# A change to a kernel

A Trainium2 kernel in raw Bass. Each change is traced through the code before it is run; then its result is given, and at the end why.

## The inputs

From the reference program:

~~~python
D_MODEL = 1024
BATCH = 1
SEQ = 2048
DEPTH = 1
DEC_BATCH = 8
DEC_SEQ = 4
PAST_LEN = 16384
PAGE_SIZE = 128
HG_WIDTH = D_MODEL // 2
HG_DK = 128
HG_DV = 128
HG_HEADS = HG_WIDTH // HG_DK
HG_CHUNK = 64
CM_WIDTH = D_MODEL - HG_WIDTH
CM_GROUPS = 4
CM_GROUP_DIM = CM_WIDTH // CM_GROUPS
CM_CHUNK = 128
IN_WIDTH = 4 * HG_WIDTH + 2 * CM_WIDTH
N_MEM = 256
X_HEADS = 4
X_HEAD_DIM = D_MODEL // X_HEADS
D_FF = 4 * D_MODEL
EPS = 1e-6
kernel_name = "hybrid_hgrn2_gmlp_memxattn_step"
_drawn_inputs = setup_inputs
def setup_inputs(seed: int = 0) -> dict:
    key = jax.random.key(seed)
    ks = jax.random.split(key, 32)
    def nrm(k, shape, scale):
        return jax.random.normal(k, shape, jnp.float32) * scale
    def gain(k, shape):
        return 1.0 + 0.02 * jax.random.normal(k, shape, jnp.float32)
    return {
        "x_prompt": nrm(ks[0], (BATCH, SEQ, D_MODEL), 1.0),
        "x_sample": nrm(ks[1], (DEC_BATCH, DEC_SEQ, D_MODEL), 1.0),
        "mem_prompt": nrm(ks[2], (BATCH, N_MEM, D_MODEL), 1.0),
        "state_hgrn": nrm(ks[3], (DEPTH, DEC_BATCH, HG_HEADS, HG_DK, HG_DV), 0.3),
        "cache_mem_k": nrm(ks[4], (DEPTH, DEC_BATCH, N_MEM, X_HEADS, X_HEAD_DIM), 1.0),
        "cache_mem_v": nrm(ks[5], (DEPTH, DEC_BATCH, N_MEM, X_HEADS, X_HEAD_DIM), 1.0),
        "lb_param": nrm(ks[6], (DEPTH + 1, HG_WIDTH), 0.5),
        "g_mix": gain(ks[7], (DEPTH, D_MODEL)),
        "w_in": nrm(ks[8], (DEPTH, D_MODEL, IN_WIDTH), D_MODEL ** -0.5),
        "hg_norm_g": gain(ks[9], (DEPTH, HG_WIDTH)),
        "ln_v_g": gain(ks[10], (DEPTH, CM_WIDTH)),
        "ln_v_b": nrm(ks[11], (DEPTH, CM_WIDTH), 0.02),
        "w_s": nrm(ks[12], (DEPTH, CM_GROUPS, CM_CHUNK, CM_CHUNK), CM_CHUNK ** -0.5),
        "b_s": gain(ks[13], (DEPTH, CM_GROUPS, CM_CHUNK)),
        "w_out": nrm(ks[14], (DEPTH, D_MODEL, D_MODEL), D_MODEL ** -0.5),
        "g_cross": gain(ks[15], (DEPTH, D_MODEL)),
        "g_mem": gain(ks[16], (DEPTH, D_MODEL)),
        "w_cq": nrm(ks[17], (DEPTH, D_MODEL, D_MODEL), D_MODEL ** -0.5),
        "w_ck": nrm(ks[18], (DEPTH, D_MODEL, D_MODEL), D_MODEL ** -0.5),
        "w_cv": nrm(ks[19], (DEPTH, D_MODEL, D_MODEL), D_MODEL ** -0.5),
        "w_co": nrm(ks[20], (DEPTH, D_MODEL, D_MODEL), D_MODEL ** -0.5),
        "g_mlp": gain(ks[21], (DEPTH, D_MODEL)),
        "w_up": nrm(ks[22], (DEPTH, D_MODEL, D_FF), D_MODEL ** -0.5),
        "w_down": nrm(ks[23], (DEPTH, D_FF, D_MODEL), D_FF ** -0.5),
        "g_final": gain(ks[24], (D_MODEL,)),
    }
def setup_inputs(seed=0):
    import zlib
    import numpy as np
    out = dict(_drawn_inputs(seed))
    spreads = {}
    factors = {'hg_norm_g': 8.0,
     'ln_v_g': 7.622,
     'ln_v_b': 7.611,
     'b_s': 6.128,
     'g_cross': 8.0,
     'g_mem': 2.848,
     'g_mlp': 3.258,
     'g_final': 8.174}
    for name, (base, spread) in spreads.items():
        noise = np.random.default_rng([zlib.crc32(name.encode()), seed]).standard_normal(out[name].shape)
        drawn = base * np.exp(spread * noise) if base else spread * noise
        out[name] = __import__('jax').numpy.asarray(drawn.astype(out[name].dtype))
    for name, factor in factors.items():
        out[name] = (out[name] * factor).astype(out[name].dtype)
    return out
~~~

## The kernel

This version passes the check below. Parts that the changes do not touch are left out, as marked.

~~~python
import concourse.bass as bass
from concourse import mybir
from contextlib import ExitStack
F32 = mybir.dt.float32
F32R = mybir.dt.float32r
ACT = mybir.ActivationFunctionType
ALU = mybir.AluOpType
AX = mybir.AxisListType
P = 128
D = 1024
KD = D // P
SEQ = 2048
# ... lines 13 to 15 left out
HG = 512
H = 4
# ... lines 18 to 21 left out
DB, DS = 8, 4
NS = DB * DS
EPS = 1e-6
# ... lines 25 to 27 left out
GROUP = 32
# ... lines 29 to 39 left out
SLV = 3
KV = 3
S_WEIGHTS = ([("zqf", "w_in", 0, 0), ("zig", "w_in", 0, D), ("zuv", "w_in", 0, 2 * D), ("wo", "w_out", 0, 0),
              ("cq", "w_cq", 0, 0), ("co", "w_co", 0, 0)]
             + [(f"up{j}", "w_up", 0, j * D) for j in range(4)] + [(f"dn{j}", "w_down", j * D, 0) for j in range(4)])
S_ORDER = [name for name, *_ in S_WEIGHTS]
# ... lines 46 to 65 left out
        self.sem, self.step, self.prime = sem, step, prime
# ... lines 67 to 76 left out
    def next(self):
        self.n += 1
        return self.n
# ... lines 80 to 92 left out
    for i, job in enumerate(mlp):
        if not last and job in (("dn", 6, 1), ("dn", 7, 1)):
# ... lines 95 to 120 left out
    def did(self, name):
        assert self.names[self.n] == name, (self.names[self.n], name)
        self.n += 1
        return self.sem
# ... lines 125 to 139 left out
def program(nc, I, O):
    jobs = Jobs()
    ctx = ExitStack()
    def sb(name, shape, dt=F32, stack=ctx):
        return stack.enter_context(nc.sbuf_tensor(name, shape, dt))
# ... lines 145 to 149 left out
    with ctx:
# ... lines 151 to 160 left out
        ident = sb("ident", [P, P])
# ... lines 162 to 164 left out
        hgg_row = sb("hgg_row", [P, HG])
# ... lines 166 to 170 left out
        gain = sb("gain", [P, D])
# ... lines 172 to 174 left out
        y0 = sb("y0", [P, 37])
        yt = sb("yt", [P, 37])
        rstd = sb("rstd", [P, 37])
# ... lines 178 to 184 stand in the diff
        a_lo = sb("a_lo", [P, KD, BT], F32R)
        with ExitStack() as z:
            sb("below_xs0", [P, 2 * D], F32, z)
            xs0 = sb("xs0", [NS, D], F32, z)
            xns0 = sb("xns0", [NS, D], F32, z)
        with ExitStack() as z:
            x = sb("x", [P, TT, D], F32, z)
        with ExitStack() as z:
# ... lines 193 to 198 left out
        with ExitStack() as z:
# ... lines 200 to 210 left out
            stats = sb("stats", [P, TT, 6], F32, z)
# ... lines 212 to 231 left out
        with ExitStack() as z:
# ... lines 233 to 237 left out
            wq = sb("wq", [P, 4, D], F32, z)
            sb("mem_nx", [P, 2, D], F32, z)
            wt_hi = [sb(f"wt_hi{i}", [P, KD, P], F32R, z) for i in range(2)]
            wt_lo = [sb(f"wt_lo{i}", [P, KD, P], F32R, z) for i in range(2)]
            mem_raw = [sb(f"mem_raw{i}", [P, 4, 512], F32, z) for i in range(2)]
            ws_raw = sb("ws_raw", [P, H, P], F32, z)
            lbp = sb("lbp", [P, 2, H], F32, z)
# ... lines 245 to 261 stand in the diff
            q_s = sb("q_s", [NS, D], F32, z)
            ca = sb("ca", [P, NM], F32, z)
            relu_s = [sb(f"relu_s{i}", [NS, 512], F32, z) for i in range(2)]
        with ExitStack() as z:
            sb("below_kts", [P, 10 * D], F32, z)
            kts = [sb(f"kts{i}", [P, KD, NM], F32, z) for i in range(2)]
        with ExitStack() as z:
# ... lines 269 to 275 stand in the diff
            below = sb("below_w_s", [P, 16936], F32, z)
            with ExitStack() as y:
                w_s = [sb(f"w_s{i}", [P, 4, D], F32, y) for i in range(2)]
# ... lines 279 to 289 stand in the diff
            with ExitStack() as y:
                sb("below_s_all", [P, 4 * D], F32, y)
                s_all = sb("s_all", [P, DB, NM], F32, y)
# ... lines 293 to 350 left out
        act_sem, dve_sem = sem("act_chain"), sem("dve_chain")
        s_consts_in, xs0_in, xs_in, gain_s_in, s0_in, vn_out, s_out_done = (
            sem(n) for n in ("s_consts_in", "xs0_in", "xs_in", "gain_s_in", "s0_in", "vn_out", "s_out_done"))
        w_s_in = [sem(f"w_s_in{i}") for i in range(2)]
        kv_in = [sem(f"kv_in{i}") for i in range(KV)]
        pe_s, act_s, dve_s = (Steps(sem(n), names) for n, names in (
            ("pe_steps", PE_STEPS), ("act_steps", ACT_STEPS), ("dve_steps", DVE_STEPS)))
        def step(name):
            steps, = (x for x in (pe_s, act_s, dve_s) if name in x.names)
            return steps.sem, steps.names.index(name) + 1
        def own_columns(m):
            return m[:, :, :, 0:DS]
        def of_request(m, k, b):
            return m[:, k].rearrange("p b s -> p (b s)")[:, b * NS:b * NS + NS]
# ... lines 365 to 367 left out
        SQ = slice(0, NS)
        def keys_part(ps, part):
            return ps[:, 2 * part:2 * part + 2, :].rearrange("p a (i m) -> p (a i) m", m=NM)
        def kv_loads(kind, r):
# ... lines 372 to 377 stand in the diff
        def done(pos, job):
            _, _, _, last, n = jobs.of[pos, job]
            if weight_tiles(job):
# ... lines 381 to 420 left out
        def feature_tiles(ps, width=P):
# ... lines 422 to 425 left out
        def _(sp):
# ... lines 427 to 477 left out
            def load_group(g):
                if g >= 3:
                    sp.wait_ge(mem_lo.sem, mem_lo.at(pos, g - 3 if g < 5 else g - 2))
                if g < 8:
                    r0, c0 = (g % 2) * 512, (g % 4 // 2) * 512
                    w = I["w_ck" if g < 4 else "w_cv"][0][r0:r0 + 512, c0:c0 + 512].rearrange("(k p) c -> p k c", p=P)
                    dst = raw_tiles(g)[:]
                else:
                    w = I["w_co"][0][(g - 8) * XD:(g - 7) * XD, :].rearrange("(k p) c -> p k c", p=P)
                    dst = raw_tiles(g)[:].rearrange("p (k a) c -> p k (a c)", k=2)
# ... lines 488 to 571 left out
            def load_product(name):
                _, w, row, col = S_WEIGHTS[S_ORDER.index(name)]
                for i in range(2):
                    sp.dma_start(w_s[i][:], I[w][0][row + 512 * i:row + 512 * i + 512, col:col + D].rearrange(
# ... lines 576 to 579 left out
                             ).then_inc(kv_in[b], 16)
            def load_gain_s(name):
                sp.dma_start(gain_s[:], I[name][0:1, :].broadcast_to([NS, D])).then_inc(gain_s_in, 16)
# ... lines 583 to 591 stand in the diff
                            sp.dma_start(w4[rows, g, :], I["w_s"][0, g, 0:DS, 0:DS].rearrange("t s -> s t")
                                         ).then_inc(s_consts_in, 16)
                        sp.dma_start(b4[rows, :], I["b_s"][0, :, 0:DS].rearrange("g t -> t g")
                                     ).then_inc(s_consts_in, 16)
                load_product("zqf")
            def sample_loads(pos, e):
                if pos == "first":
                    if e in (1, 2):
                        sp.wait_ge(*step(("zqf", "zig")[e - 1]))
                        load_product(("zig", "zuv")[e - 1])
                    if e == 3:
                        sp.wait_ge(*step("zuv"))
                        sp.dma_start(s0[:], I["state_hgrn"][0].rearrange("b h k v -> k b h v")).then_inc(s0_in, 16)
# ... lines 605 to 608 left out
                if pos == "second":
# ... lines 610 to 619 left out
                    if e == 6:
                        sp.wait_ge(*step(f"kt{DB - 1}"))
# ... lines 622 to 681 left out
        def _(pe):
# ... lines 683 to 736 left out
            def to_columns(name, ps, tiles):
                for i, t in enumerate(tiles):
                    m = nc.tensor.transpose(ps[:, i * NS:i * NS + NS], t, ident[0:NS, 0:NS])
                m.then_inc(pe_s.did(name), 1)
            def tiles_of(t, n=KD):
                return [t[:, k * P:k * P + P] for k in range(n)]
# ... lines 743 to 801 left out
            def within_chunk(pos, u):
# ... lines 803 to 807 left out
                for j in range(2):
                    keys, queries = kq[:, 0, c, 2 * p + j], kq[:, 1, c, 2 * p + j]
                    for l in range(LEVELS):
# ... lines 811 to 813 left out
                        for g in range(P // GROUP):
                            own = slice(g * GROUP, g * GROUP + GROUP)
                            if l < GROUP_LEVELS:
                                to = ps[own, 3, (2 * l + j) * GROUP:(2 * l + j + 1) * GROUP]
                                q = queries[:, own]
                                if l:
                                    to, q = (t.rearrange("p (n w) -> p n w", w=w)[:, :, w // 2:] for t in (to, q))
                            else:
# ... lines 822 to 824 left out
                                to, q = ps[own, 2, j * P + right.start:j * P + right.stop], queries[:, right]
# ... lines 826 to 935 left out
            def sample_products(pos, e, point):
# ... lines 937 to 944 left out
                def product(name, src=xt):
                    for i in range(2):
                        pe.wait_ge(w_s_in[i], 16 * (S_ORDER.index(name) + 1))
                    for k in range(KD):
                        for c in range(2):
                            rows = slice((2 * (k % 2) + c) * NS, (2 * (k % 2) + c + 1) * NS)
                            m = nc.tensor.matmul(ps[rows, 0, :], src[:, k, :], w_s[k // 4][:, k % 4, c * 512:c * 512 + 512],
                                                 start=(k < 2), stop=(k >= KD - 2))
                    m.then_inc(pe_s.did(name), 1)
                def keys_transposed(r):
                    b, n = kv_loads("k", r)
                    pe.wait_ge(kv_in[b], 16 * n)
                    for k in range(KD):
                        for t in range(MT):
                            m = nc.tensor.transpose(ps[:, k // 2, (k % 2) * NM + t * P:(k % 2) * NM + t * P + P],
# ... lines 960 to 970 stand in the diff
                        b, n = kv_loads("v", r)
                        pe.wait_ge(kv_in[b], 16 * n)
# ... lines 973 to 980 left out
                if (pos, e, point) == ("first", 1, "b"):
                    pe.wait_ge(*step("zfq"))
                    to_columns("zt", ps[:, 1, :], tiles_of(zfq[:, 0, :], H) + tiles_of(zfq[:, 1, :], H))
                if (pos, e, point) == ("first", 2, "a"):
                    product("zig")
                if (pos, e, point) == ("first", 2, "b"):
                    pe.wait_ge(*step("scaled"))
# ... lines 988 to 1010 stand in the diff
                        m = nc.tensor.matmul(ps[SQ, 1, g * P:g * P + P], ws_s[:, g].rearrange("p b t -> p (b t)"),
                                             vn_s[:, g * P:g * P + P], start=True, stop=True)
                    m.then_inc(pe_s.did("mix"), 1)
                if (pos, e, point) == ("first", 5, "a"):
                    pe.wait_ge(*step("kd_rows"))
                    pe.wait_ge(*step("vm"))
                    states(0)
                if (pos, e, point) == ("first", 5, "b"):
                    pe.wait_ge(*step("new0"))
# ... lines 1020 to 1026 stand in the diff
                if (pos, e, point) == ("second", 1, "b"):
                    pe.wait_ge(*step("xn2"))
                    to_columns("n2", ps[:, 1, :], tiles_of(xns))
# ... lines 1030 to 1032 left out
                if (pos, e, point) == ("second", 2, "b"):
                    pe.wait_ge(*step("q_rows"))
                    to_columns("qt", ps[:, 1, :], tiles_of(q_s))
                if pos == "second" and 3 <= e <= 6:
# ... lines 1037 to 1043 left out
                    if point == "c":
# ... lines 1045 to 1047 left out
                        for i in range(2):
                            for k in (0, 2, 4, 6, 1, 3, 5, 7):
                                rows = slice(k // 2 * NS, k // 2 * NS + NS)
# ... lines 1051 to 1076 left out
                if (pos, e) in ups:
# ... lines 1078 to 1081 left out
                    if point == "b":
                        pe.wait_ge(*step(f"sq{j}"))
# ... lines 1084 to 1090 left out
        def _(act):
            link = Links(act_sem)
            tables = nc.scalar.preload_act_table_set
            def rsqrt(pos, tag, n):
                tables("natural_log_exp_and_others")
                act.wait_ge(var_ready.sem, var_ready.at(pos, tag))
                c = slice(stat(tag), stat(tag) + n)
                nc.scalar.activation(lnv[:, c], var[:, c], ACT.Ln).then_inc(act_sem, 1)
                act.wait_ge(act_sem, link.next())
                nc.scalar.activation(y0[:, c], lnv[:, c], ACT.Exp, scale=-0.5).then_inc(rstd0_ready.sem, 1)
            def squares(tag, tiles, junk):
# ... lines 1102 to 1113 stand in the diff
                nc.scalar.activation(dst, src, ACT.Copy, scale=scale).then_inc(hi_ready.sem, 1)
            def n1_squares(pos, p):
                t = 2 * p
# ... lines 1117 to 1125 left out
            def split_hi(g):
# ... lines 1127 to 1129 left out
                nc.scalar.copy(ring_half(g)[:, :, 0, :], raw_tiles(g)[:]).then_inc(mem_hi.sem, 1)
            def rows_out(name, c):
# ... lines 1132 to 1134 left out
                nc.scalar.copy(kn[c][:], out_of(pos, (name, c))[:, 0:MT, :]).then_inc(evacuated_of(pos, (name, c)), 1)
# ... lines 1136 to 1184 left out
            def sample_scalar(pos, e):
                ps = half[other_half(pos, e)]
                if (pos, e) == ("first", 1):
# ... lines 1188 to 1192 left out
                    nc.scalar.activation(qq_s[:], zt[:, 1], ACT.Sigmoid).then_inc(act_s.did("sig"), 1)
                if (pos, e) == ("first", 2):
                    tables("natural_log_exp_and_others")
                    act.wait_ge(*step("sig"))
                    for h in range(H):
                        ins = nc.scalar.activation(bb_s[:, h, :], bb_s[:, h, :], ACT.Ln, scale=oml[:, h:h + 1],
                                                   bias=lb[:, h:h + 1])
                    ins.then_inc(act_s.did("logf"), 1)
                    act.wait_ge(*step("args"))
                    nc.scalar.activation(dec_s[:], dec_s[:], ACT.Abs).then_inc(act_sem, 1)
                    act.wait_ge(act_sem, link.next())
                    nc.scalar.activation(dec_s[:], dec_s[:], ACT.Exp, scale=-1.0).then_inc(act_s.did("decays"), 1)
                    tables("sigmoid_and_others")
# ... lines 1206 to 1212 stand in the diff
                    nc.scalar.activation(vn_s[:], vn_s[:], ACT.Gelu_apprx_tanh).then_inc(act_s.did("zv_gelu"), 1)
                    nc.scalar.activation(u_s[:], u_s[:], ACT.Gelu_apprx_tanh).then_inc(act_s.did("zu_gelu"), 1)
                    rsqrt_s("ln", 1, var_s, lnv_s, y0_s)
                    act.wait_ge(*step("vn"))
# ... lines 1217 to 1224 stand in the diff
                    act.wait_ge(vn_out, 16)
                if (pos, e) == ("second", 1):
                    rsqrt_s("n2", 1, var_s, lnv_s, y0_s)
                if pos == "second" and 3 <= e <= 6:
                    for i in range(2):
                        r = 2 * (e - 3) + i
                        act.wait_ge(*step(f"kt{r}"))
                        nc.scalar.copy(kts[i][:, 0:4, :], keys_part(ps, 0)).then_inc(act_s.did(f"kts{r}_0"), 1)
                    act.wait_ge(*step(f"sc{e - 3}"))
                    nc.scalar.copy(s_all[:, 2 * (e - 3):2 * (e - 3) + 2, :], ps[:, 0, :].rearrange("p (i m) -> p i m", m=NM)
                                   ).then_inc(act_s.did(f"s_rows{e - 3}"), 1)
                if (pos, e) == ("second", 7):
# ... lines 1237 to 1241 left out
                    ins.then_inc(act_s.did("p_exp"), 1)
                    act.wait_ge(*step("pt"))
                    nc.scalar.copy(p_t[:, 0:8, :], ps[:, 0:2, :].rearrange("p a (i c) -> p (a i) c", c=P)
                                   ).then_inc(act_s.did("pt_0"), 1)
                if (pos, e) == ("third", 1):
                    act.wait_ge(*step("pv0"))
                    nc.scalar.copy(ca[:], ps[:, 0, 0:XD]).then_inc(act_s.did("ca0"), 1)
# ... lines 1249 to 1254 left out
            def block_scalar(pos, b, last):
# ... lines 1256 to 1266 left out
                def unit_out(u):
# ... lines 1268 to 1278 left out
                    for j in range(2):
                        i = 2 * p + j
                        ins = nc.scalar.activation(osq[:, j, :], vv[:, c, i * P:i * P + P], ACT.Square,
                                                   accum_out=ss[:, 4 * c + i:4 * c + i + 1])
# ... lines 1283 to 1333 left out
                def exps(g, t):
                    act.wait_ge(max_ready.sem, max_ready.at(pos, g * TT + t))
                    ps = out_of(pos, ("sc", g))
                    for j in range(2):
                        h = 2 * g + j
                        ins = nc.scalar.activation(pp[:, t, h * NM:h * NM + NM], ps[:, t, j * NM:j * NM + NM], ACT.Exp,
                                                   scale=rstd[:, stat("n2") + t:stat("n2") + t + 1],
# ... lines 1341 to 1373 left out
        def _(dve):
# ... lines 1375 to 1419 left out
                    scaled_row("n1" + "ab"[p], i, xn[:, t + i, :], nx[i][:])
            def n1_lo(pos, p):
                dst, src = pair(pos, p, a_lo)
# ... lines 1423 to 1440 stand in the diff
                nc.vector.tensor_tensor_reduce(out=dst, in0=src, in1=src, scale=1.0, scalar=0.0, op0=ALU.mult, op1=ALU.add,
                                               accum_out=stats[0][SQ, 0:1]).then_inc(dve_sem, 1)
                dve.wait_ge(dve_sem, link.next())
                newton_s(tag, 1, 1.0 / D, stats)
                nc.vector.scalar_tensor_tensor(dst, src, stats[4][SQ, 0:1], g, ALU.mult, ALU.mult
                                               ).then_inc(dve_s.did(name), 1)
            def columns(job, name, ps, n=KD, dst=xt):
                dve.wait_ge(*step(job))
                nc.vector.tensor_copy(dst[:, 0:n, :], ps[:, 0:n * NS].rearrange(
                    "p (k s) -> p k s", s=NS)).then_inc(dve_s.did(name), 1)
            stats_s = (ss_s, var_s, y0_s, yt_s, rstd_s)
            def split_lo(g):
                dve.wait_ge(mem_hi.sem, mem_hi.at(pos, g))
                nc.vector.tensor_tensor(ring_half(g)[:, :, 1, :], raw_tiles(g)[:], ring_half(g)[:, :, 0, :].bitcast(F32),
                                        ALU.subtract).then_inc(mem_lo.sem, 1)
# ... lines 1456 to 1471 left out
            for g in range(1, P // GROUP):
                rows = slice(g * GROUP, g * GROUP + GROUP)
# ... lines 1474 to 1511 left out
            nc.vector.tensor_tensor(ws_t[:], half[1][:, 3, :].rearrange("p (g c) -> p g c", c=P),
                                    masks[:, 7:8, :].to_broadcast([P, H, P]), ALU.mult).then_inc(setup_ready, 1)
# ... lines 1514 to 1525 left out
            def quadrant(ps, c, p):
                return ps[(2 * p + c) * NS:(2 * p + c + 1) * NS, 0, :]
            def product_rows(job, ps, dst):
                dve.wait_ge(*step(job))
                for c in range(2):
                    ins = nc.vector.tensor_copy(dst[c], quadrant(ps, c, 0))
                ins.then_inc(dve_sem, 1)
                dve.wait_ge(dve_sem, link.next())
# ... lines 1534 to 1539 stand in the diff
                    for c in range(2):
                        col = slice(c * 512, c * 512 + 512)
                        ins = nc.vector.tensor_tensor(xs[:, col], quadrant(ps, c, p), xs[:, col], ALU.add)
# ... lines 1543 to 1545 left out
                ins.then_inc(dve_s.did(name), 1)
                dve.wait_ge(*step(name))
            def sample_vector(pos, e):
                ps = half[other_half(pos, e)]
                if (pos, e) == ("first", 1):
                    product_rows("zqf", ps, (zfq[:, 1, :], zfq[:, 0, :])).then_inc(dve_s.did("zfq"), 1)
# ... lines 1552 to 1554 left out
                    nc.vector.tensor_tensor(qq_s[:], qq_s[:], ps[:, 1, H * NS:2 * H * NS].rearrange(
                        "p (h s) -> p h s", s=NS), ALU.mult).then_inc(dve_s.did("qq"), 1)
                if (pos, e) == ("first", 2):
                    dve.wait_ge(*step("logf"))
                    lf = requests(bb_s[:])
                    for t in range(1, DS):
                        nc.vector.tensor_tensor(lf[:, :, t], lf[:, :, t], lf[:, :, t - 1], ALU.add).then_inc(dve_sem, 1)
                        dve.wait_ge(dve_sem, link.next())
                    for l in range(1, SLV):
                        w = 1 << l
                        src, dst = (t.rearrange("p h (n w) -> p (h n) w", w=w) for t in (bb_s[:], dec_s[:, l - 1]))
# ... lines 1566 to 1568 left out
                    nc.vector.tensor_tensor(requests(dec_s[:, SLV]), lf[:, :, DS - 1:DS].to_broadcast(
                        [P, H * DB, DS]), lf, ALU.subtract).then_inc(dve_s.did("args"), 1)
                    dve.wait_ge(*step("decays"))
                    for l in range(1, SLV):
                        w = 1 << l
                        v, k, q = (t.rearrange("p h (n w) -> p (h n) w", w=w) for t in (dec_s[:, l - 1], kk_s[:], qq_s[:]))
                        nc.vector.tensor_tensor(v[:, :, 0:w // 2], v[:, :, 0:w // 2], k[:, :, 0:w // 2], ALU.mult)
                        nc.vector.tensor_tensor(v[:, :, w // 2:w], v[:, :, w // 2:w], q[:, :, w // 2:w], ALU.mult)
                    for h in range(H):
# ... lines 1578 to 1591 stand in the diff
                    product_rows("zuv", ps, (u_s[:], vn_s[:])).then_inc(dve_s.did("zuv_rows"), 1)
                    nc.vector.memset(qe_m[:], 0.0).then_inc(dve_sem, 1)
# ... lines 1594 to 1610 stand in the diff
                    dve.wait_ge(dve_sem, link.next())
                    nc.vector.tensor_tensor(vn_s[:], vn_s[:], lnb_row[SQ, :], ALU.add).then_inc(dve_s.did("vn"), 1)
                    for h in range(H):
                        ins = nc.vector.tensor_tensor(qe_m[:, h, :, 0:DS],
                                                      dec_s[:, SLV - 1, h].rearrange("p (b t) -> p b t", t=DS),
                                                      qq_s[:, h].rearrange("p (b t) -> p b t", t=DS), ALU.mult)
# ... lines 1617 to 1628 stand in the diff
                        col = slice(g * P, g * P + P)
# ... lines 1630 to 1655 stand in the diff
                if (pos, e) == ("second", 1):
                    dve.wait_ge(xs_in, 16)
                    product_added("wo", "x_wo", ps)
                    dve.wait_ge(gain_s_in, 16)
                    norm_s("n2", "xn2", xs[:], xns[:], gain_s[:], stats_s)
                    columns("n2", "xt2", ps[:, 1, :])
                if (pos, e) == ("second", 2):
                    product_rows("cq", ps, (q_s[:, 0:512], q_s[:, 512:D])).then_inc(dve_s.did("q_rows"), 1)
                    columns("qt", "qt_cols", ps[:, 1, :])
                if pos == "second" and 3 <= e <= 6:
                    for i in range(2):
                        r = 2 * (e - 3) + i
                        dve.wait_ge(*step(f"kt{r}"))
                        nc.vector.tensor_copy(kts[i][:, 4:8, :], keys_part(ps, 1)).then_inc(dve_s.did(f"kts{r}_1"), 1)
                if (pos, e) == ("second", 7):
                    dve.wait_ge(*step(f"s_rows{DB // 2 - 1}"))
                    nc.vector.tensor_reduce(mx_s[:], s_all[:], AX.X, ALU.max, negate=True).then_inc(dve_sem, 1)
                    dve.wait_ge(dve_sem, link.next())
                    nc.vector.tensor_scalar(mx_s[:], mx_s[:], ATT_SCALE, None, ALU.mult).then_inc(dve_s.did("max"), 1)
# ... lines 1675 to 1677 left out
                    nc.vector.tensor_tensor(rinv_s[:], rinv_s[:], own[:], ALU.mult).then_inc(dve_sem, 1)
                    dve.wait_ge(dve_sem, link.next())
                    nc.vector.tensor_tensor(s_all[:], s_all[:], rinv_s[:, :, None].to_broadcast([P, DB, NM]), ALU.mult
                                            ).then_inc(dve_s.did("p_rows"), 1)
                    dve.wait_ge(*step("pt"))
                    nc.vector.tensor_copy(p_t[:, 8:16, :], ps[:, 2:4, :].rearrange("p a (i c) -> p (a i) c", c=P)
                                          ).then_inc(dve_s.did("pt_1"), 1)
                if pos == "third" and e in (2, 3):
                    dve.wait_ge(*step(f"pv{e - 1}"))
                    dve.wait_ge(*step("ca0" if e == 2 else "ca1"))
                    nc.vector.tensor_tensor(ca[:], ps[:, 0, 0:XD], ca[:], ALU.add).then_inc(dve_s.did(f"ca{e - 1}"), 1)
# ... lines 1689 to 1712 left out
            def block_vector(pos, last):
# ... lines 1714 to 1759 left out
                def mixed(t):
# ... lines 1761 to 1961 left out
    arrays, I = {}, {}
# ... lines 1963 to 1965 left out
        I[name] = nc.dram_tensor(f"in_{name}", a.shape, _mybir.dt.from_np(a.dtype), kind="ExternalInput").ap()
# ... lines 1967 to 1970 left out
~~~

## The check

Each version is built for the chip and then run in the instruction-level simulator with its race detector on. The run must end, and the outputs must be finite and agree with the reference within bounds. A version can fail by a data race, a semaphore race, a deadlock, NaN or inf, wrong values, a read of memory that it has not written, or a refusal by the build. The simulator fills memory that was never written with NaN and refuses most reads of bytes that still belong to an earlier tile.

## Change 1, to the kernel above

~~~diff
--- before.py
+++ after.py
@@ -178,7 +178,7 @@
         state = sb("state", [P, H, P])
         own = sb("own", [P, DB])
         tri_own = sb("tri_own", [NS, DB, DS])
-        masks_s = sb("masks_s", [NS, SLV, NS])
+        masks_s = sb("masks_s", [P, SLV, NS])
         w4 = sb("w4", [NS, H, DS])
         b4 = sb("b4", [NS, H])
         a_hi = sb("a_hi", [P, KD, BT], F32R)
@@ -245,17 +245,15 @@
             lbm = sb("lbm", [P, H], F32, z)
         with ExitStack() as z:
             sb("below_rows_s", [P, 10 * D], F32, z)
-            v_s, gate_s, u_s, vn_s = (sb(n, [NS, HG], F32, z) for n in ("v_s", "gate_s", "u_s", "vn_s"))
+            u_s, vn_s = (sb(n, [NS, HG], F32, z) for n in ("u_s", "vn_s"))
+            v_s, gate_s, kd_s, o_s = (sb(n, [P, P], F32, z) for n in ("v_s", "gate_s", "kd_s", "o_s"))
             zfq = sb("zfq", [NS, 2, HG], F32, z)
             kk_s, qq_s, bb_s = (sb(n, [P, H, NS], F32, z) for n in ("kk_s", "qq_s", "bb_s"))
             dec_s = sb("dec_s", [P, SLV + 1, H, NS], F32, z)
-            att_s = sb("att_s", [NS, H, NS], F32, z)
+            att_s = sb("att_s", [P, NS], F32, z)
         with ExitStack() as z:
-            sb("below_tmp_s", [P, 11 * D], F32, z)
-            tmp_s = sb("tmp_s", [NS, H, SLV, NS], F32, z)
-        with ExitStack() as z:
-            sb("below_kd_s", [P, 12 * D], F32, z)
-            kd_s, o_s = (sb(n, [NS, HG], F32, z) for n in ("kd_s", "o_s"))
+            sb("below_tmp_s", [P, 10 * D], F32, z)
+            tmp_s = sb("tmp_s", [P, SLV, NS], F32, z)
         with ExitStack() as z:
             sb("below_xns", [P, 10 * D], F32, z)
             xns = sb("xns", [NS, D], F32, z)
@@ -269,7 +267,7 @@
             sb("below_small_s", [P, 16696], F32, z)
             ws_s = sb("ws_s", [NS, H, DB, DS], F32, z)
             el_s = sb("el_s", [P, H, DB], F32, z)
-            ss_s, var_s, lnv_s, y0_s, yt_s, rstd_s = (sb(n, [NS, H], F32, z) for n in (
+            ss_s, var_s, lnv_s, y0_s, yt_s, rstd_s = (sb(n, [P, H], F32, z) for n in (
                 "ss_s", "var_s", "lnv_s", "y0_s", "yt_s", "rstd_s"))
             st_s, mx_s, sum_s, rinv_s = (sb(n, [P, DB], F32, z) for n in ("st_s", "mx_s", "sum_s", "rinv_s"))
         with ExitStack() as z:
@@ -279,11 +277,11 @@
                 xt = sb("xt", [P, KD, NS], F32, y)
             with ExitStack() as y:
                 s0 = sb("s0", [P, DB, H, P], F32, y)
-                vm = sb("vm", [NS, DB, HG], F32, y)
+                vm = sb("vm", [P, DB, P], F32, y)
             with ExitStack() as y:
                 sb("below_qe_m", [P, 4 * D], F32, y)
                 qe_m = sb("qe_m", [P, H, DB, SG], F32, y)
-                osq_s = sb("osq_s", [NS, HG], F32, y)
+                osq_s = sb("osq_s", [P, P], F32, y)
             with ExitStack() as y:
                 kv = [sb(f"kv{i}", [P, MT, D], F32, y) for i in range(KV)]
                 p_t = sb("p_t", [P, DB * MT, P], F32, y)
@@ -372,6 +370,8 @@
             order = [r % 2 for r in range(DB)] + [i for g in V_GROUPS for i in range(len(g))]
             n = r + (DB if kind == "v" else 0)
             return order[n], sum(i == order[n] for i in order[:n + 1])
+        def head_rows(h):
+            return slice(h * NS, h * NS + NS)
         def other_half(pos, e):
             h, *_ = jobs.of[pos, ("up", e)]
             return 1 - h
@@ -583,9 +583,9 @@
             def first_sample_loads():
                 with nc.allow_non_contiguous_dma(reason="small constants"):
                     for h in range(H):
-                        sp.dma_start(own[h * NS:h * NS + NS, :], I["c_own"]).then_inc(s_consts_in, 16)
+                        sp.dma_start(own[head_rows(h), :], I["c_own"]).then_inc(s_consts_in, 16)
+                        sp.dma_start(masks_s[head_rows(h)], I["c_masks_s"]).then_inc(s_consts_in, 16)
                     sp.dma_start(tri_own[:], I["c_tri_own"]).then_inc(s_consts_in, 16)
-                    sp.dma_start(masks_s[:], I["c_masks_s"]).then_inc(s_consts_in, 16)
                     for r in range(DB):
                         rows = slice(r * DS, r * DS + DS)
                         for g in range(H):
@@ -960,11 +960,9 @@
                                                     kv[b][:, t, k * P:k * P + P], ident[:])
                     m.then_inc(pe_s.did(f"kt{r}"), 1)
                 def states(i):
-                    for j in range(4 * i, 4 * i + 4):
-                        h, r0 = divmod(j, 2)
-                        col = slice(h * P, h * P + P)
-                        m = nc.tensor.matmul(ps[:, j % 4, :], kd_s[:, col], vm[:, 4 * r0:4 * r0 + 4, col], start=True,
-                                             stop=True)
+                    for h in range(H):
+                        rows = head_rows(h)
+                        m = nc.tensor.matmul(ps[:, h, :], kd_s[rows, :], vm[rows, 4 * i:4 * i + 4, :], start=True, stop=True)
                     m.then_inc(pe_s.did(f"st{i}"), 1)
                 def attended(i):
                     for j, r in enumerate(V_GROUPS[i]):
@@ -988,23 +986,23 @@
                     for h in range(H):
                         for l in range(SLV):
                             lhs, rhs = (kk_s[:, h, :], qq_s[:, h, :]) if l == 0 else [dec_s[:, l - 1, h, :]] * 2
-                            c = (h * SLV + l) * NS
-                            m = nc.tensor.matmul(ps[SQ, 1, c:c + NS], lhs, rhs, start=True, stop=True)
+                            m = nc.tensor.matmul(ps[head_rows(h), 1, l * NS:l * NS + NS], lhs, rhs, start=True, stop=True)
                     m.then_inc(pe_s.did("lv"), 1)
                     for h in range(H):
-                        m = nc.tensor.transpose(ps[SQ, 2, h * P:h * P + P], dec_s[:, SLV, h, :], ident[:])
+                        m = nc.tensor.matmul(ps[head_rows(h), 2, 0:P], dec_s[:, SLV, h, :], ident[:], start=True, stop=True)
                     m.then_inc(pe_s.did("kt"), 1)
                 if (pos, e, point) == ("first", 3, "a"):
                     product("zuv")
                 if (pos, e, point) == ("first", 4, "a"):
                     pe.wait_ge(s0_in, 16)
                     pe.wait_ge(*step("qe"))
+                    for r in range(DB):
+                        for h in range(H):
+                            nc.tensor.matmul(ps[head_rows(h), 0, 0:P], of_request(qe_m, h, r), s0[:, r, h, :],
+                                             start=(r == 0), stop=False)
                     for h in range(H):
-                        o = ps[SQ, 0, h * P:h * P + P]
-                        nc.tensor.matmul(o, att_s[:, h, :], v_s[:, h * P:h * P + P], start=True, stop=False)
-                        for r in range(DB):
-                            m = nc.tensor.matmul(o, of_request(qe_m, h, r), s0[:, r, h, :], start=False,
-                                                 stop=(r == DB - 1))
+                        rows = head_rows(h)
+                        m = nc.tensor.matmul(ps[rows, 0, 0:P], att_s[rows, :], v_s[rows, :], start=False, stop=True)
                     m.then_inc(pe_s.did("o"), 1)
                 if (pos, e, point) == ("first", 4, "b"):
                     for g in range(H):
@@ -1020,7 +1018,8 @@
                     states(1)
                 if (pos, e, point) == ("first", 6, "a"):
                     pe.wait_ge(*step("mixed"))
-                    to_columns("ot", ps[:, 0, :], tiles_of(o_s, H) + tiles_of(u_s, H))
+                    nc.tensor.transpose(ps[:, 0, 0:P], o_s[:], ident[:])
+                    to_columns("ot", ps[:, 0, P:2 * P], tiles_of(u_s, H))
                 if (pos, e, point) == ("second", 1, "a"):
                     pe.wait_ge(*step("xt_ot"))
                     product("wo")
@@ -1102,12 +1101,12 @@
                 for i, t in enumerate(tiles):
                     ins = nc.scalar.activation(junk[i], t, ACT.Square, accum_out=ss[:, stat(tag) + i:stat(tag) + i + 1])
                 ins.then_inc(ssq_ready.sem, 1)
-            def rsqrt_s(tag, n, v, l, y):
+            def rsqrt_s(tag, n, v, l, y, rows=SQ):
                 tables("natural_log_exp_and_others")
                 act.wait_ge(*step("var_" + tag))
-                nc.scalar.activation(l[SQ, 0:n], v[SQ, 0:n], ACT.Ln).then_inc(act_sem, 1)
+                nc.scalar.activation(l[rows, 0:n], v[rows, 0:n], ACT.Ln).then_inc(act_sem, 1)
                 act.wait_ge(act_sem, link.next())
-                nc.scalar.activation(y[SQ, 0:n], l[SQ, 0:n], ACT.Exp, scale=-0.5
+                nc.scalar.activation(y[rows, 0:n], l[rows, 0:n], ACT.Exp, scale=-0.5
                                      ).then_inc(act_s.did("rstd_" + tag), 1)
             def round_hi(pos, job, dst, src, scale=1.0):
                 act.wait_ge(*done(pos, job))
@@ -1206,7 +1205,7 @@
                     act.wait_ge(*step("zig_rows"))
                     nc.scalar.activation(gate_s[:], gate_s[:], ACT.Sigmoid).then_inc(act_s.did("gate"), 1)
                     act.wait_ge(*step("kt"))
-                    nc.scalar.copy(kd_s[:], ps[SQ, 2, :]).then_inc(act_s.did("kd_rows"), 1)
+                    nc.scalar.copy(kd_s[:], ps[:, 2, 0:P]).then_inc(act_s.did("kd_rows"), 1)
                 if (pos, e) == ("first", 3):
                     tables("gelu_apprx_tanh_and_others")
                     act.wait_ge(*step("zuv_rows"))
@@ -1217,8 +1216,8 @@
                     act.dma_start(O[6][0].rearrange("b t c -> (b t) c"), vn_s[:]).then_inc(vn_out, 16)
                 if (pos, e) == ("first", 4):
                     act.wait_ge(*step("o"))
-                    nc.scalar.copy(o_s[:], ps[SQ, 0, :]).then_inc(act_s.did("o_rows"), 1)
-                    rsqrt_s("o", H, var_s, lnv_s, y0_s)
+                    nc.scalar.copy(o_s[:], ps[:, 0, 0:P]).then_inc(act_s.did("o_rows"), 1)
+                    rsqrt_s("o", 1, var_s, lnv_s, y0_s, slice(0, P))
                 if (pos, e) == ("first", 5):
                     act.wait_ge(*step("new1"))
                     act.dma_start(O[3][0].rearrange("b h k v -> k b h v"), s0[:]).then_inc(s_out_done, 16)
@@ -1423,18 +1422,18 @@
                 rest_lo(pos, ("n1", p), dst, pair(pos, p, a_hi)[0], src)
             pos = "mem"
             dve.wait_ge(mem_in, 48)
-            def newton_s(tag, n, inv, stats):
+            def newton_s(tag, n, inv, stats, rows=SQ):
                 sq, v, y, t, r = stats
                 if inv:
-                    nc.vector.tensor_scalar(v[SQ, 0:n], sq[SQ, 0:n], inv, EPS, ALU.mult, ALU.add
+                    nc.vector.tensor_scalar(v[rows, 0:n], sq[rows, 0:n], inv, EPS, ALU.mult, ALU.add
                                             ).then_inc(dve_s.did("var_" + tag), 1)
                 dve.wait_ge(*step("rstd_" + tag))
-                nc.vector.scalar_tensor_tensor(t[SQ, 0:n], y[SQ, 0:n], -0.5, y[SQ, 0:n], ALU.mult, ALU.mult
+                nc.vector.scalar_tensor_tensor(t[rows, 0:n], y[rows, 0:n], -0.5, y[rows, 0:n], ALU.mult, ALU.mult
                                                ).then_inc(dve_sem, 1)
                 dve.wait_ge(dve_sem, link.next())
-                nc.vector.tensor_tensor(t[SQ, 0:n], t[SQ, 0:n], v[SQ, 0:n], ALU.mult).then_inc(dve_sem, 1)
+                nc.vector.tensor_tensor(t[rows, 0:n], t[rows, 0:n], v[rows, 0:n], ALU.mult).then_inc(dve_sem, 1)
                 dve.wait_ge(dve_sem, link.next())
-                nc.vector.scalar_tensor_tensor(r[SQ, 0:n], t[SQ, 0:n], 1.5, y[SQ, 0:n], ALU.add, ALU.mult
+                nc.vector.scalar_tensor_tensor(r[rows, 0:n], t[rows, 0:n], 1.5, y[rows, 0:n], ALU.add, ALU.mult
                                                ).then_inc(dve_sem, 1)
                 dve.wait_ge(dve_sem, link.next())
             def norm_s(tag, name, src, dst, g, stats):
@@ -1534,6 +1533,20 @@
                 for c in range(2):
                     ins = nc.vector.tensor_tensor(dst[c], quadrant(ps, c, 1), dst[c], ALU.add)
                 return ins
+            def product_head_rows(job, ps, dst):
+                dve.wait_ge(*step(job))
+                for p in range(2):
+                    for c in range(2):
+                        for h in range(H):
+                            to, part = dst[c][head_rows(h), :], quadrant(ps, c, p)[:, h * P:h * P + P]
+                            if p == 0:
+                                ins = nc.vector.tensor_copy(to, part)
+                            else:
+                                ins = nc.vector.tensor_tensor(to, part, to, ALU.add)
+                    if p == 0:
+                        ins.then_inc(dve_sem, 1)
+                        dve.wait_ge(dve_sem, link.next())
+                return ins
             def product_added(job, name, ps):
                 dve.wait_ge(*step(job))
                 for p in range(2):
@@ -1578,14 +1591,13 @@
                         nc.vector.tensor_copy(el_s[:, h, :],
                                               dec_s[:, SLV - 1, h].rearrange("p (b t) -> p b t", t=DS)[:, :, DS - 1])
                     nc.vector.tensor_tensor(dec_s[:, SLV], dec_s[:, SLV], kk_s[:], ALU.mult).then_inc(dve_s.did("scaled"), 1)
-                    product_rows("zig", ps, (v_s[:], gate_s[:])).then_inc(dve_s.did("zig_rows"), 1)
-                    dve.wait_ge(s_consts_in, 16 * (H + 2 + 5 * DB))
+                    product_head_rows("zig", ps, (v_s, gate_s)).then_inc(dve_s.did("zig_rows"), 1)
+                    dve.wait_ge(s_consts_in, 16 * (2 * H + 1 + 5 * DB))
                     dve.wait_ge(*step("lv"))
-                    nc.vector.tensor_tensor(tmp_s[:], ps[SQ, 1, 0:H * SLV * NS].rearrange("p (h l s) -> p h l s", l=SLV, s=NS),
-                                            masks_s[:, None, :, :].to_broadcast([NS, H, SLV, NS]), ALU.mult
-                                            ).then_inc(dve_sem, 1)
+                    nc.vector.tensor_tensor(tmp_s[:], ps[:, 1, 0:SLV * NS].rearrange("p (l s) -> p l s", s=NS),
+                                            masks_s[:], ALU.mult).then_inc(dve_sem, 1)
                     dve.wait_ge(dve_sem, link.next())
-                    nc.vector.tensor_reduce(att_s[:], tmp_s[:].rearrange("p h l s -> p h s l"), AX.X, ALU.add
+                    nc.vector.tensor_reduce(att_s[:], tmp_s[:].rearrange("p l s -> p s l"), AX.X, ALU.add
                                             ).then_inc(dve_s.did("att"), 1)
                 if (pos, e) == ("first", 3):
                     dve.wait_ge(*step("att"))
@@ -1594,17 +1606,19 @@
                     nc.vector.tensor_tensor(ws_s[:], w4[:, :, None, :].to_broadcast([NS, H, DB, DS]),
                                             tri_own[:, None, :, :].to_broadcast([NS, H, DB, DS]), ALU.mult)
                     dve.wait_ge(*step("gate"))
-                    nc.vector.tensor_tensor(gate_s[:], gate_s[:], hgg_row[SQ, :], ALU.mult)
+                    for h in range(H):
+                        rows = head_rows(h)
+                        nc.vector.tensor_tensor(gate_s[rows, :], gate_s[rows, :], hgg_row[rows, h * P:h * P + P], ALU.mult)
                     dve.wait_ge(*step("zv_gelu"))
                     nc.vector.bn_stats(st_s[SQ, 0:6], vn_s[:]).then_inc(dve_sem, 1)
                     link.next()
                     dve.wait_ge(dve_sem, link.next())
-                    nc.vector.tensor_copy(yt_s[:, 0:1], st_s[SQ, 0:1])
+                    nc.vector.tensor_copy(yt_s[SQ, 0:1], st_s[SQ, 0:1])
                     nc.vector.bn_aggr(st_s[SQ, 6:8], st_s[SQ, 0:6]).then_inc(dve_sem, 1)
                     dve.wait_ge(dve_sem, link.next())
-                    nc.vector.tensor_scalar(var_s[:, 0:1], st_s[SQ, 7:8], EPS, None, ALU.add).then_inc(dve_s.did("var_ln"), 1)
+                    nc.vector.tensor_scalar(var_s[SQ, 0:1], st_s[SQ, 7:8], EPS, None, ALU.add).then_inc(dve_s.did("var_ln"), 1)
                     newton_s("ln", 1, None, stats_s)
-                    nc.vector.tensor_scalar(vn_s[:], vn_s[:], st_s[SQ, 6:7], rstd_s[:, 0:1], ALU.subtract, ALU.mult
+                    nc.vector.tensor_scalar(vn_s[:], vn_s[:], st_s[SQ, 6:7], rstd_s[SQ, 0:1], ALU.subtract, ALU.mult
                                             ).then_inc(dve_sem, 1)
                     dve.wait_ge(dve_sem, link.next())
                     nc.vector.tensor_tensor(vn_s[:], vn_s[:], lng_row[SQ, :], ALU.mult).then_inc(dve_sem, 1)
@@ -1617,12 +1631,10 @@
                     ins.then_inc(dve_s.did("qe"), 1)
                 if (pos, e) == ("first", 4):
                     dve.wait_ge(*step("o_rows"))
-                    nc.vector.tensor_tensor(osq_s[:], o_s[:], o_s[:], ALU.mult).then_inc(dve_sem, 1)
+                    nc.vector.tensor_tensor_reduce(out=osq_s[:], in0=o_s[:], in1=o_s[:], scale=1.0, scalar=0.0, op0=ALU.mult,
+                                                   op1=ALU.add, accum_out=ss_s[:, 0:1]).then_inc(dve_sem, 1)
                     dve.wait_ge(dve_sem, link.next())
-                    nc.vector.tensor_reduce(ss_s[:], osq_s[:].rearrange("p (h c) -> p h c", h=H), AX.X, ALU.add
-                                            ).then_inc(dve_sem, 1)
-                    dve.wait_ge(dve_sem, link.next())
-                    newton_s("o", H, 1.0 / P, stats_s)
+                    newton_s("o", 1, 1.0 / P, stats_s, slice(0, P))
                     dve.wait_ge(*step("mix"))
                     dve.wait_ge(*step("zu_gelu"))
                     for g in range(H):
@@ -1630,26 +1642,22 @@
                         ins = nc.vector.scalar_tensor_tensor(u_s[:, col], ps[SQ, 1, col], b4[:, g:g + 1], u_s[:, col],
                                                              ALU.add, ALU.mult)
                     ins.then_inc(dve_s.did("mixed_cm"), 1)
-                    for h in range(H):
-                        col = slice(h * P, h * P + P)
-                        ins = nc.vector.scalar_tensor_tensor(o_s[:, col], o_s[:, col], rstd_s[:, h:h + 1], gate_s[:, col],
-                                                             ALU.mult, ALU.mult)
-                    ins.then_inc(dve_s.did("mixed"), 1)
+                    nc.vector.scalar_tensor_tensor(o_s[:], o_s[:], rstd_s[:, 0:1], gate_s[:], ALU.mult, ALU.mult
+                                                   ).then_inc(dve_s.did("mixed"), 1)
                     for h in range(H):
                         ins = nc.vector.tensor_tensor(s0[:, :, h, :], s0[:, :, h, :],
                                                       el_s[:, h, :, None].to_broadcast([P, DB, P]), ALU.mult)
                     ins.then_inc(dve_sem, 1)
                 if (pos, e) == ("first", 5):
-                    nc.vector.tensor_tensor(vm[:], v_s[:, None, :].to_broadcast([NS, DB, HG]),
-                                            own[SQ, :, None].to_broadcast([NS, DB, HG]), ALU.mult
+                    nc.vector.tensor_tensor(vm[:], v_s[:, None, :].to_broadcast([P, DB, P]),
+                                            own[:, :, None].to_broadcast([P, DB, P]), ALU.mult
                                             ).then_inc(dve_s.did("vm"), 1)
                     dve.wait_ge(dve_sem, link.next())
                     for i in range(2):
                         dve.wait_ge(*step(f"st{i}"))
-                        for j in range(4 * i, 4 * i + 4):
-                            h, r0 = divmod(j, 2)
-                            t = s0[:, 4 * r0:4 * r0 + 4, h, :]
-                            ins = nc.vector.tensor_tensor(t, ps[:, j % 4, :].rearrange("p (b v) -> p b v", v=P), t, ALU.add)
+                        for h in range(H):
+                            t = s0[:, 4 * i:4 * i + 4, h, :]
+                            ins = nc.vector.tensor_tensor(t, ps[:, h, :].rearrange("p (b v) -> p b v", v=P), t, ALU.add)
                         ins.then_inc(dve_s.did(f"new{i}"), 1)
                 if (pos, e) == ("first", 6):
                     columns("ot", "xt_ot", ps[:, 0, :])
~~~

### Trace

1. The diff, in order.
   - `masks_s` goes from `[NS, ..]` to `[P, ..]`.
   - In the sample zone, `u_s, vn_s` move first. `v_s, gate_s, kd_s, o_s` become `[P, P]` and `att_s` becomes `[P, NS]`. `tmp_s` becomes `[P, SLV, NS]` at 10·D.
   - The small statistics get P partitions. `vm` becomes `[P, DB, P]` and `osq_s` becomes `[P, P]`.
   - `head_rows(h)` is added, and the constant loads make four mask copies.
   - PE: `states`, `lv`, `kt`, `o` and `ot` use head quadrants, in banks 0 to 3 of the sample half.
   - ACT: `rsqrt_s` gains `rows`; the `kd_s` and `o_s` copies read 128 partitions by 128 columns.
   - DVE: `newton_s` gains `rows` and `product_head_rows` is added. The constants count, mask product, gate product, norm, `vm` and state sums change.

2. Constants. Partitions 0-31 alone of `masks_s` were filled before; do the new rows get data? `masks_s[head_rows(h)]` for h = 0..3 fills 0-31, 32-63, 64-95 and 96-127. Increments: own 4, masks 4, tri_own 1, and 8 trips of 4 + 1 make 40, total 49. The wait is `16 * (2 * H + 1 + 5 * DB)` = 16·49. It is the full total, so no partial completion can meet it. Bytes per partition stay at 384.

3. Zone layout, in floats from the zone base.
   - Old: v 10D, gate 10.5D, u 11D, vn 11.5D, zfq 12D-13D, kk/qq/bb to 13.375D, dec to 13.875D, att to 14D.
   - New: u 10D-10.5D, vn to 11D, then v, gate, kd and o at 128 each to 11.5D. zfq runs to 12.5D, kk/qq/bb to 12.875D, dec to 13.375D, and att adds 32. The extent shrinks.
   - `tmp_s` at 10D spans 96 floats, inside `u_s`. Its writer and reader are in ("first", 2). `u_s` is first written by `product_rows("zuv", ...)` in ("first", 3), behind `dve.wait_ge(*step("att"))`. No live bytes are lost.
   - `zfq` now writes 11.5D-12D in e = 1 instead of e = 3. The old zfq and kk/qq/bb already used 12D-13.375D then. The setup tenants' exact offsets are partly left out, so nothing printed shows a conflict.

4. Is `xns` (10D-11D) a new hazard? It used to cover v and gate; it now covers `u_s` and `vn_s`, and `vn_s` is the source of the DMA counted by `vn_out`. The first write is the junk output of `norm_s("n2", ...)`, before the wait on `rstd_n2`, so that wait does not cover it. ACT executes `act.wait_ge(vn_out, 16)` in ("first", 5). Between there and ("second", 1), ACT must finish e = 6 and 7 and the block work whose results PE and DVE consume, such as `exps` for `pos`. DVE reaches the write only after `product_added("wo", ...)`, whose PE job follows those blocks in PE's stream. The chain runs through partly hidden lines, but at that distance it is strongly implied. The `u_s` reader is the PE transposes of "ot"; "wo" waits for `xt_ot`, which follows them.

5. `product_head_rows("zig", ...)`. For p = 0, c = 0, h = 0 it copies PSUM rows 0-31, columns 0-127, to `v_s[0:32]`. For p = 1, c = 1, h = 3 it adds PSUM rows 96-127, columns 384-511, to `gate_s[96:128]`. PE's row quadrant is 2·(k%2)+c, matching `quadrant` = 2p+c. Each add has one PSUM and one SBUF input, so there is no second PSUM input and no pair of SBUF inputs in different quadrants. Between p = 0 and p = 1 there is one increment and one wait, as `product_rows` had. The last add carries `zig_rows`.

6. `lv` and `kt`. For h = 3, l = 2 the output is `ps[96:128, 1, 64:96]`. Starting each l clears bits in that bank and quadrant only, not data; nothing accumulates, so earlier columns survive. `kt` is `dec_s[:, SLV, h, :].T @ ident`, [32, 128], which is the transpose. All 128 partitions of bank 2, columns 0-127, are written before ACT's copy waits on `kt`. Meanwhile DVE reads bank 0, then bank 1 after `lv`; PE is then in bank 2, so banks differ. The mask product reads 96 columns on 128 partitions, all written. The reduce over l yields `att_s` [key, query] per head.

7. `o`. Trip r = 0 issues `start=True` once for each h, each into its own quadrant of bank 0. Does the start for h = 1 clear h = 0's bits? The Trainium skill's PSUM page states that the zero region is the bank times the quadrants written, and each output is exactly 32 partitions, so no. Trips r = 1..7 add. Then `att_s[rows, :]` and `v_s[rows, :]` share partitions 32h..32h+31, K = 32, and add on that head's quadrant. `att_s` and `v_s` were written before `qe` in DVE order, and PE waits on `qe`.

8. Row tiles in step 7: the four last matmuls use row tiles 0, 32, 64, 96 and may overlap in bank 0. The same skill page measures a collision for different row tiles in one bank × quadrant, and clean runs of two engines in different quadrants of one bank; it also quotes the vendor's broader statement that row tiles cannot share a bank. Each output here is in its own quadrant, the diagonal. By the quadrant rule this is clean; by the broader wording it stays a small risk. A full-K matmul ahead occupies all row groups, a mix the old `o` group (K = 32 then K = 128) also had.

9. `states(i)`. For h = 0..3 the output is bank h, 512 columns from `vm[rows, 4i:4i+4, :]`, K = 32. Row tiles go to different banks, which avoids step 8's question. `vm` on 128 partitions comes from `v_s` times `own`, and `own` was filled for every head. DVE adds bank h to `s0[:, 4i:4i+4, h, :]`; requests and heads match. `states(1)` follows `new0`. `vm` (4D-5D) covers `qe_m`, whose PE reads finished before `o_rows`, which DVE waited on.

10. Norm. `tensor_tensor_reduce` fills `ss_s[:, 0:1]` on 128 partitions, then var, `rsqrt_s("o", 1, ..., slice(0, P))` and Newton use the same rows. One dve_sem increment and one wait were removed together, so `link` keeps step. The scale 1/P suits one head of 128 per row. `osq_s` lies after `qe_m`, outside `vm`. LayerNorm operands were narrowed to `SQ`, matching 32-partition `vn_s`. The gate product slices `hgg_row[rows, h*P:...]`, both inputs in one quadrant; `hgg_row` is allocated on P rows, its load left out.

11. `ot`. Transposing the [128, 128] `o_s` puts head h, token s in column 32h + s, the old tile order. `u_s` fills columns 128-255, and `columns` reads 0:256. The wait on `mixed` covers both `o_s` and, by DVE order, `mixed_cm`.

12. Weighing. No certain fault was found. The riskiest new accesses are the early junk write of `xns` over `vn_s`, closed by `act.wait_ge(vn_out, 16)` and the work after it, and the diagonal row tiles in bank 0, closed by `ps[rows, 0, 0:P]` keeping each in its own quadrant. Layout, counts and values agree; a pass is forecast, with a race as the leftover risk.

Verdict before the run: it passes the check (chance of passing: 83 in 100).

### Result

The version passed the check. It also gave the right result on a Trainium2 chip.

## Why change 1 passed

A near version failed with a data race:

~~~text
RaceCondition: Single-core race (core 0)
WRITE(tmp_s) without proper synchronization with prior op WRITE(v_s) which is DVE instruction #482, but this WRITE is only synchronized with DVE instructions through #481.
Prior Instruction I-21010 : DVE TensorTensor wait:S[dve_chain]>=86 out=[dt.float32@v_s_set:[[128, 32], [1, 128]]] in=[dt.float32@half0_set+131072:[[2048, 32], [1, 128]], dt.float32@v_s_set:[[128, 32], [1, 128]]] op=AluOpType.add 
Current Instruction I-21020 : DVE TensorTensor wait:S[pe_steps]>=5 out=[dt.float32@tmp_s_set:[[96, 128], [1, 96]]] in=[dt.float32@half0_set+512:[[2048, 128], [1, 96]], dt.float32@masks_s_set:[[96, 128], [1, 96]]] op=AluOpType.mult  update:S[dve_chain]++1
~~~

From that version to this one:

~~~diff
--- before.py
+++ after.py
@@ -253,5 +253,5 @@
             att_s = sb("att_s", [P, NS], F32, z)
         with ExitStack() as z:
-            sb("below_tmp_s", [P, 11 * D], F32, z)
+            sb("below_tmp_s", [P, 10 * D], F32, z)
             tmp_s = sb("tmp_s", [P, SLV, NS], F32, z)
         with ExitStack() as z:
~~~

The easiest break was the shared storage around `tmp_s`. In the new zone `u_s` runs from 10·D to 10.5·D and `vn_s` to 11·D, and `v_s` occupies the 128 floats from 11·D. `sb("below_tmp_s", [P, 10 * D], F32, z)` puts the 96 floats of `tmp_s` inside `u_s`. That storage is free: the reduce that reads `tmp_s` increments `att`, and DVE passes `dve.wait_ge(*step("att"))` before `product_rows("zuv", ...)` first writes `u_s`.

With `11 * D`, `tmp_s` lay on columns 0 to 95 of `v_s`. The message names this pair. I-21010 reads `half0_set+131072`, which is 64 × 2048, so partition 64 and quadrant 2: the first p = 1 add into `v_s`. I-21020 is the mask product. It follows waits on `s_consts_in` and `lv` only, and none covers that add; the message says synchronised only through #481. The rule is the message's, and the Trainium skill's VectorE page likewise says the DRAIN is no data-visibility fence.

Ordering alone would not have saved the near version: `tmp_s` would still destroy values of `v_s` that `o` and `vm` read later (not run). Before the change, 11·D was the old `u_s`, protected by the same `att` wait.

The trace in hindsight. The forecast was right. Step 3 decided it: it recomputed the zone, placed `tmp_s` at 10·D inside `u_s`, and closed the reuse with the `att` wait. Step 12 ranked other places as riskier, but the near version broke at this one.



Step 4 rested partly on left-out lines for the `vn_out` to `xns` ordering, and said so; the checker now reports no race there. Step 3 left the setup tenants' offsets open, and step 9 relied on the left-out `SG` for the extent of `qe_m`; neither produced a fault. The doubt in step 8 about diagonal row tiles in bank 0 gave no wrong value in the reported chip run; that run does not establish a general rule.

To carry over. When buffers in an overlaid SBUF zone are resized or reordered, recompute the offset of each scratch tile placed by its own filler, and check that whatever now shares its bytes is dead and that a semaphore wait or an explicit drain, not same-engine order, separates the accesses.
